# Column means summed in PSUM by accumulating matmuls in the norm statistics, with a later load of the convolution weights and a shorter warm-up

A Trainium2 kernel in Tile, reviewed for correctness before it was run.

## The reference

~~~python
import jax, jax.numpy as jnp
from jax import lax
import numpy as np
D_MODEL = 1024
BATCH = 1
SEQ = 512
DEPTH = 2
DEC_BATCH = 8
DEC_SEQ = 16
PAST_LEN = 512
CHUNK = 64
LEFT_CHUNKS = 8
BAND_LEFT = LEFT_CHUNKS * CHUNK
BAND = BAND_LEFT + CHUNK
N_HEADS = 16
HEAD_DIM = D_MODEL // N_HEADS
CONV_WIDTH = 31
CONV_HIST = CONV_WIDTH - 1
FFN_HIDDEN = -(-8 * D_MODEL // (3 * 256)) * 256
REL_CLIP = 128
N_REL = 2 * REL_CLIP + 1
N_A_LAYERS = DEPTH // 2
N_B_LAYERS = DEPTH - N_A_LAYERS
EPS = 1e-6
NEG_INF = -1e30
kernel_name = "yoco_conformer_chunk_band_attention_stream_step"
def rms_norm(x, g):
    xf = x.astype(jnp.float32)
    y = xf * lax.rsqrt(jnp.mean(xf * xf, axis=-1, keepdims=True) + EPS)
    return (y * g.astype(jnp.float32)).astype(x.dtype)
def layer_norm(x, g, b):
    xf = x.astype(jnp.float32)
    mu = jnp.mean(xf, axis=-1, keepdims=True)
    var = jnp.mean(jnp.square(xf - mu), axis=-1, keepdims=True)
    y = (xf - mu) * lax.rsqrt(var + EPS)
    return (y * g.astype(jnp.float32) + b.astype(jnp.float32)).astype(x.dtype)
def swiglu_ffn(h, g, w_in, w_out):
    a, b = jnp.split(rms_norm(h, g) @ w_in, 2, axis=-1)
    return h + (jax.nn.silu(a) * b) @ w_out
def conv_module(h, hist, g, w_pw1, b_pw1, w_dw, b_dw, ln_g, ln_b, w_pw2, b_pw2):
    a, gate = jnp.split(rms_norm(h, g) @ w_pw1 + b_pw1, 2, axis=-1)
    glu = a * jax.nn.sigmoid(gate)
    full = jnp.concatenate([hist.astype(glu.dtype), glu], axis=1)
    y = lax.conv_general_dilated(
        full, w_dw[:, None, :].astype(full.dtype), window_strides=(1,), padding="VALID",
        dimension_numbers=("NWC", "WIO", "NWC"), feature_group_count=D_MODEL) + b_dw
    y = jax.nn.silu(layer_norm(y, ln_g, ln_b))
    return h + y @ w_pw2 + b_pw2, full[:, -CONV_HIST:]
def rel_bias_band(table, n_q, n_k, left):
    dist = jnp.arange(n_q)[:, None] + left - jnp.arange(n_k)[None, :]
    idx = jnp.clip(dist, -REL_CLIP, REL_CLIP) + REL_CLIP
    return table[:, idx].astype(jnp.float32)
def band_attention_prompt(q, k, v, table):
    B, T, H, Dh = q.shape
    nc = T // CHUNK
    scale = HEAD_DIM ** -0.5
    pad = ((0, 0), (BAND_LEFT, 0), (0, 0), (0, 0))
    kp = jnp.pad(k, pad)
    vp = jnp.pad(v, pad)
    bias = rel_bias_band(table, CHUNK, BAND, BAND_LEFT)
    q_chunks = q.reshape(B, nc, CHUNK, H, Dh).transpose(1, 0, 2, 3, 4)
    def one_chunk(args):
        c, q_blk = args
        start = c * CHUNK
        k_blk = lax.dynamic_slice_in_dim(kp, start, BAND, axis=1)
        v_blk = lax.dynamic_slice_in_dim(vp, start, BAND, axis=1)
        s = jnp.einsum("bqhd,bkhd->bhqk", q_blk, k_blk).astype(jnp.float32) * scale + bias
        valid = (start - BAND_LEFT + jnp.arange(BAND)) >= 0
        s = jnp.where(valid[None, None, None, :], s, NEG_INF)
        p = jax.nn.softmax(s, axis=-1).astype(v_blk.dtype)
        return jnp.einsum("bhqk,bkhd->bqhd", p, v_blk)
    out = lax.map(one_chunk, (jnp.arange(nc), q_chunks))
    return out.transpose(1, 0, 2, 3, 4).reshape(B, T, H * Dh)
def band_attention_sample(q, k_all, v_all, table):
    B, S, H, Dh = q.shape
    W = k_all.shape[1] - S
    scale = HEAD_DIM ** -0.5
    bias = rel_bias_band(table, S, W + S, W)
    s = jnp.einsum("bqhd,bkhd->bhqk", q, k_all).astype(jnp.float32) * scale + bias
    p = jax.nn.softmax(s, axis=-1).astype(v_all.dtype)
    return jnp.einsum("bhqk,bkhd->bqhd", p, v_all).reshape(B, S, H * Dh)
def run_trunk(x, conv_hist, past_k, past_v,
              norm_conv, w_pw1, b_pw1, w_dw, b_dw, ln_g, ln_b, w_pw2, b_pw2,
              norm_kv, w_kv, norm_attn, w_q, w_o, rel_bias,
              norm_ffn, w_ffn_in, w_ffn_out, norm_final):
    B, T, _ = x.shape
    h = x
    new_hist = []
    k = v = None
    for l in range(DEPTH):
        if l < N_A_LAYERS:
            h, st = conv_module(h, conv_hist[l], norm_conv[l], w_pw1[l], b_pw1[l], w_dw[l],
                                b_dw[l], ln_g[l], ln_b[l], w_pw2[l], b_pw2[l])
            new_hist.append(st)
        else:
            if l == N_A_LAYERS:
                k, v = jnp.split(rms_norm(h, norm_kv) @ w_kv, 2, axis=-1)
                k = k.reshape(B, T, N_HEADS, HEAD_DIM)
                v = v.reshape(B, T, N_HEADS, HEAD_DIM)
            j = l - N_A_LAYERS
            q = (rms_norm(h, norm_attn[j]) @ w_q[j]).reshape(B, T, N_HEADS, HEAD_DIM)
            if past_k is None:
                o = band_attention_prompt(q, k, v, rel_bias[j])
            else:
                o = band_attention_sample(q, jnp.concatenate([past_k.astype(k.dtype), k], axis=1),
                                          jnp.concatenate([past_v.astype(v.dtype), v], axis=1),
                                          rel_bias[j])
            h = h + o @ w_o[j]
        h = swiglu_ffn(h, norm_ffn[l], w_ffn_in[l], w_ffn_out[l])
    return rms_norm(h, norm_final), jnp.stack(new_hist, axis=0), k, v
def setup_inputs(seed: int = 0) -> dict:
    key = jax.random.key(seed)
    ks = jax.random.split(key, 32)
    D, F, HD = D_MODEL, FFN_HIDDEN, N_HEADS * HEAD_DIM
    cache_rows = min(BAND_LEFT, PAST_LEN)
    def nrm(k, shape, scale):
        return jax.random.normal(k, shape, jnp.float32) * scale
    return {
        "x_prompt": nrm(ks[0], (BATCH, SEQ, D), 1.0),
        "x_sample": nrm(ks[1], (DEC_BATCH, DEC_SEQ, D), 1.0),
        "cache_conv": nrm(ks[2], (N_A_LAYERS, DEC_BATCH, CONV_HIST, D), 0.5),
        "cache_k": nrm(ks[3], (DEC_BATCH, cache_rows, N_HEADS, HEAD_DIM), 1.0),
        "cache_v": nrm(ks[4], (DEC_BATCH, cache_rows, N_HEADS, HEAD_DIM), 1.0),
        "norm_conv": 1.0 + nrm(ks[5], (N_A_LAYERS, D), 0.01),
        "w_pw1": nrm(ks[6], (N_A_LAYERS, D, 2 * D), D ** -0.5),
        "b_pw1": nrm(ks[7], (N_A_LAYERS, 2 * D), 0.01),
        "w_dw": nrm(ks[8], (N_A_LAYERS, CONV_WIDTH, D), CONV_WIDTH ** -0.5),
        "b_dw": nrm(ks[9], (N_A_LAYERS, D), 0.01),
        "ln_g": 1.0 + nrm(ks[10], (N_A_LAYERS, D), 0.01),
        "ln_b": nrm(ks[11], (N_A_LAYERS, D), 0.01),
        "w_pw2": nrm(ks[12], (N_A_LAYERS, D, D), D ** -0.5),
        "b_pw2": nrm(ks[13], (N_A_LAYERS, D), 0.01),
        "norm_kv": 1.0 + nrm(ks[14], (D,), 0.01),
        "w_kv": nrm(ks[15], (D, 2 * HD), D ** -0.5),
        "norm_attn": 1.0 + nrm(ks[16], (N_B_LAYERS, D), 0.01),
        "w_q": nrm(ks[17], (N_B_LAYERS, D, HD), D ** -0.5),
        "w_o": nrm(ks[18], (N_B_LAYERS, HD, D), HD ** -0.5),
        "rel_bias": nrm(ks[19], (N_B_LAYERS, N_HEADS, N_REL), 0.2),
        "norm_ffn": 1.0 + nrm(ks[20], (DEPTH, D), 0.01),
        "w_ffn_in": nrm(ks[21], (DEPTH, D, 2 * F), D ** -0.5),
        "w_ffn_out": nrm(ks[22], (DEPTH, F, D), F ** -0.5),
        "norm_final": 1.0 + nrm(ks[23], (D,), 0.01),
    }
def reference(x_prompt, x_sample, cache_conv, cache_k, cache_v,
              norm_conv, w_pw1, b_pw1, w_dw, b_dw, ln_g, ln_b, w_pw2, b_pw2,
              norm_kv, w_kv, norm_attn, w_q, w_o, rel_bias,
              norm_ffn, w_ffn_in, w_ffn_out, norm_final):
    weights = (norm_conv, w_pw1, b_pw1, w_dw, b_dw, ln_g, ln_b, w_pw2, b_pw2,
               norm_kv, w_kv, norm_attn, w_q, w_o, rel_bias,
               norm_ffn, w_ffn_in, w_ffn_out, norm_final)
    B, T, _ = x_prompt.shape
    zero_hist = jnp.zeros((N_A_LAYERS, B, CONV_HIST, D_MODEL), x_prompt.dtype)
    y_prompt, conv_prompt, k_full, v_full = run_trunk(x_prompt, zero_hist, None, None, *weights)
    keep = min(BAND_LEFT, T)
    k_prompt = k_full[:, T - keep:]
    v_prompt = v_full[:, T - keep:]
    y_sample, conv_sample, k_sample, v_sample = run_trunk(x_sample, cache_conv, cache_k, cache_v, *weights)
    return (y_prompt, y_sample, conv_prompt, conv_sample, k_prompt, v_prompt, k_sample, v_sample)
_drawn_inputs = setup_inputs
def setup_inputs(seed=0):
    import zlib
    import numpy as np
    out = dict(_drawn_inputs(seed))
    spreads = {}
    factors = {'norm_conv': 5.064,
     'b_pw1': 5.259,
     'b_dw': 3.99,
     'ln_g': 7.641,
     'ln_b': 7.876,
     'b_pw2': 4.632,
     'norm_kv': 23.48,
     'norm_attn': 33.34,
     'rel_bias': 10.666,
     'norm_ffn': 6.19,
     'norm_final': 33.823,
     'cache_k': 4.098,
     'cache_v': 8.0}
    for name, (base, spread) in spreads.items():
        noise = np.random.default_rng([zlib.crc32(name.encode()), seed]).standard_normal(out[name].shape)
        drawn = base * np.exp(spread * noise) if base else spread * noise
        out[name] = __import__('jax').numpy.asarray(drawn.astype(out[name].dtype))
    for name, factor in factors.items():
        out[name] = (out[name] * factor).astype(out[name].dtype)
    return out
~~~

## The kernel before

This version passed the check below.

Parts that the change does not touch are left out, as marked.

~~~python
from contextlib import ExitStack, contextmanager, nullcontext
import concourse.bass as bass
import concourse.tile as tile
from concourse import mybir
from concourse._compat import with_exitstack
from concourse.masks import make_identity
F32 = mybir.dt.float32
F32R = mybir.dt.float32r
I32 = mybir.dt.int32
AF = mybir.ActivationFunctionType
ALU = mybir.AluOpType
PSUM = bass.MemoryType.PSUM
P = 128
D = 1024
KT = D // P
F = 2816
FT = F // P
H = 16
NP = H // 2
DH = 64
T = 512
NB = 8
SB = 16
W = 31
HIST = W - 1
SEG = HIST + SB
NSC = NB * SEG
NPC = HIST + T + 2
RELW = 384
NT = T + NB * SB
EPS = 1e-6
NEG = -1e30
MEAN_AT, SPREAD_AT, STATS1_AT = 4, 6, 1
GR = ((0, 256), (256, 384))
GS = ((0, 320), (320, 320))
FP = 6, 5
LSUM, YORD = (6, KT), (0, 1, 6, 2, 3, 7, 4, 5)
WARM_END = 5
HP = 2000
CUT, LCUT = 8, (7, 7)
GAPS, GAPS1 = (1, 12, 2), (5, 3, 12, 4)
POOLED = 14, 21, 26, W
# ... lines 43 to 45 left out
SQ = 'aaaaaaaa'
NB1 = 2
CVT = 4
HA = T + NB * SB - 320 - NB * SB
NXA, NXB = NB * SEG + HIST + HA, HIST + 320
SSQ = 'avavavaa'
SCUT = 8
CB, QB = 7, 1
NSTD = 3
NH = NT // 2
X11, X21, XT2, XT1, XT3, XT4, X22 = range(7)
NCH, CW = 3, 6
HIX = {X11: 0, X21: 1, XT1: 2, XT2: 3, XT3: 4, X22: 5, XT4: 6}
QORD = """50' a0 a1 10' 50" 10" 20 60' 30' 51' 60" 30" 51" 70 11 21 40 61 31 52 71 12 22 41 62 32 53 72
          13 23 42 63 33"""
BO = ["A f4 s0 s1 w f3 b00 f1 b01 f1 b02 f1 b10 f1 b11 f1 b12 f1 t0 f1 t1 f1 n0 f1 n1 f1 c0 c1 P f1 d0 f1 d1 f*"] * 8
BO[1] = BO[6] = "A f4 s0 s1 w f4 b00 f2 b01 f1 b02 f1 b10 f1 b11 f1 b12 f2 t0 f1 t1 f1 n0 f1 n1 c0 c1 P e0 e1"
BO[7] = "A f2 s0 s1 f2 w f3 b00 f1 b01 b02 f1 b10 f1 b11 b12 f1 t0 f1 t1 f1 n0 n1 c0 c1 P f1 e0 e1 f*"
FILL = 20, 19, 28, 27, 28, 20, 19, 16
SETS = "k1 v1 k2 k3 o0 k4 v2 k5 o1 k6 v3 k7 o2"
LAG = 1
SSQ1 = 'aaaaaaaa'
WARM = 30, 9, 5, 0
LNO = ((0, 1, 4, 5, 6, 3, 2, 7), (0, 1, 4, 2, 3, 5, 6, 7))
PLAN = ("a0 y x1 b0 b1 q0 dp1s0 c2 ds1p2 D3 C4 S3 q3 C5 E6 u S4 A4 F6 u k ds2 B4 E7 e S5 A5 F7 f k k k S6 A6 "
        "p S7 A7 n s0 m w1")
HELD, HELD2 = {(2, 0): 8}, {(2, 0): 18}
V_NCONV, V_BPW1, V_BDW, V_LNG, V_LNB, V_BPW2 = 0, 8, 24, 32, 40, 48
V_NKV, V_NATT, V_NFFN, V_NFIN, V_N = 56, 64, 72, 88, 96
V_DW, V_DW4, V_NDW = 0, KT * W, KT * W + KT * 32
@with_exitstack
def tile_trunk(ctx, tc, xT, vecs, hist, w_pw1, w_pw2, w_in0, w_out0, w_os0, w_in1, w_out1, w_os1,
               w_kq, w_v, w_o, rel, kc, vc, y_out, convp_out, convs_out, k_out, v_out):
    nc = tc.nc
    cst = ctx.enter_context(tc.tile_pool(name="cst", bufs=1))
    wp = ctx.enter_context(tc.tile_pool(name="wp", bufs=2))
    early = tps = ExitStack()
    xp = early.enter_context(tc.tile_pool(name="xp", bufs=1))
    w2 = early.enter_context(tc.tile_pool(name="w2", bufs=2, space=PSUM))
# ... lines 85 to 89 left out
    mm = tps.enter_context(tc.tile_pool(name="mm0", bufs=4, space=PSUM))
    tp = tps.enter_context(tc.tile_pool(name="tp0", bufs=2))
# ... lines 92 to 94 left out
    def mmt(n=512):
        return mm.tile([P, n], F32, tag="mm", name=nm("mm"))
    def w2t():
        return w2.tile([P, 1024], F32, tag="w2", name=nm("w2"))
    h = cst.tile([P, KT, NT], F32, name="h", tag="h")
    norm_end = {"xh": [], "n": [], "t": None}
    def load_x(g):
        g0, n = gr[g]
        for k in range(0, KT, 2):
            norm_end["x"] = nc.sync.dma_start(h[:, k:k + 2, g0:g0 + n], xT[g][:, k:k + 2, :]).ins
    load_x(0)
    vec = cst.tile([P, V_N], F32, name="vec", tag="vec")
    nc.scalar.dma_start(vec, vecs[:, 0:V_N])
    ident = cst.tile([P, P], F32, name="ident", tag="ident")
    make_identity(nc, ident)
    mhalf = cst.tile([P, 4], F32, name="mhalf", tag="mhalf")
    nc.gpsimd.memset(mhalf, -0.5)
    onec = cst.tile([P, 1], F32, name="onec", tag="onec")
    nc.gpsimd.memset(onec, 1.0 / D)
    hb1 = cst.tile([P, 2 * KT], F32, name="hb1", tag="hb1")
    nc.vector.tensor_scalar(out=hb1, in0=vec[:, V_BPW1:V_BPW1 + 2 * KT], scalar1=0.5,
# ... lines 116 to 124 left out
    def warm(n):
        pt = mmt()
        for _ in range(n):
            end = nc.tensor.matmul(pt[:, 0:P], ident, ident, start=True, stop=True)
        return end.ins
    def wsplit(src, k, n, parts=1, pool=0, cuts=1, gains=None, late=False, ties=()):
        raw = wp.tile([P, 2048], F32, tag="raw", name=nm("raw"))
        hi = wp.tile([P, 2048], F32R, tag="whi", name=nm("whi"))
        lo = wp.tile([P, 2048], F32R, tag="wlo", name=nm("wlo"))
        sz = k * n
        if parts > 1:
            nc.sync.dma_start(raw[:, :sz].rearrange("p (m c) -> p m c", m=parts), src)
        else:
            src = src if len(src.shape) == 2 else src.rearrange("p m c -> p (m c)")
            for i in range(cuts):
                a, b = sz * i // cuts, sz * (i + 1) // cuts
                with behind(norm_end["x"]) if cuts > 2 else nullcontext():
                    nc.sync.dma_start(raw[:, a:b], src[:, a:b])
        if gains is not None:
            for a, b, gain in gains:
# ... lines 145 to 168 left out
    def new_xs(g):
        n = gr[g][1]
        return (xp.tile([P, KT, n], F32R, tag=f"xh{g}", name=nm("xh")),
                xp.tile([P, KT, n], F32R, tag=f"xl{g}", name=nm("xl")))
    def mm3(ps, wts, xs, first=True, stop=True):
        last = len(wts) - 1
        for i, ((wh, wl), (xh, xl)) in enumerate(zip(wts, xs)):
            nc.tensor.matmul(ps, wh, xh, start=(first and i == 0), stop=False)
            nc.tensor.matmul(ps, wl, xh, start=False, stop=False)
            end = nc.tensor.matmul(ps, wh, xl, start=False, stop=(stop and i == last))
        return end
    def square(s, n, eng="a", q=None):
        if q is None:
            q = tp.tile([P, tw[0]], F32, tag=sqt[0], name=nm("sq"))
# ... lines 183 to 188 left out
    def tiles(n):
        return [min(t, n - P) for t in range(0, n, P)]
    mean_end = [None]
    def colmean(st, pieces, n, cut, tag, eng=nc.gpsimd, accp=None, late=(KT, None)):
        nt = len(tiles(n))
        srcs = []
        prev = acc = None
        for i, s in enumerate(pieces[:cut]):
# ... lines 197 to 199 left out
            if acc is None:
                acc = accp or tp.tile([P, tw[0]], F32, tag=sqt[1], name=nm("acc"), bufs=sqt[2])
            with tc.issue_after(late[1]) if i >= late[0] else nullcontext():
                norm_end["acc"] = eng.tensor_tensor(out=acc[:, :n], in0=prev, in1=s(),
                                                    op=ALU.add).ins
            prev = acc[:, :n]
        if prev is not None:
            srcs.append(lambda: prev)
        srcs += pieces[cut:]
        w = len(srcs)
        for k, f in enumerate(srcs):
            s = f()
            for t, a in enumerate(tiles(n)):
                mean_end[0] = nc.tensor.matmul(st[:, 512 + t * w + k:513 + t * w + k], s[:, a:a + P],
                                               onec, start=True, stop=True).ins
        r = tp.tile([P, 4], F32, tag=tag, name=nm(tag))
        if w > 1:
            nc.vector.tensor_reduce(out=r[:, :nt],
                                    in_=st[:, 512:512 + nt * w].rearrange("p (t k) -> p t k", k=w),
                                    op=ALU.add, axis=mybir.AxisListType.X)
            return r, r[:, :nt]
        return r, st[:, 512:512 + nt]
    norm_spread, cover = [None], []
    def spread(st, r, n, ins=False):
        for t, a in enumerate(tiles(n)):
            end = nc.tensor.matmul(st[:, a:a + P], r[:, t:t + 1].to_broadcast([P, P]), ident,
                                   start=True, stop=True)
        norm_spread[0] = end.ins
        return end.ins if ins else st[:, :n]
    def rsqrt(y, v):
        u = tp.tile([P, 4], F32, tag="rsu", name=nm("rsu"))[:, :y.shape[-1]]
# ... lines 231 to 238 left out
    def rstd_bc(pieces, n, engs=SQ, cut=CUT, r2=None, eng=nc.gpsimd, newton=False,
                accp=None, sqs=None, hook=None):
        st = w2t()
        nt = len(tiles(n))
        r, v = colmean(st, [lambda s=s, e=e, i=i: square(s, n, e, sqs and sqs[i])
                         for i, (s, e) in enumerate(zip(pieces, engs))], n,
                       cut, "rst", eng, accp)
        norm_end["rst"] = nc.vector.tensor_scalar(out=r[:, :nt], in0=v, scalar1=EPS, scalar2=None,
                                                  op0=ALU.add).ins
        if r2 is None:
            r2 = tp.tile([P, 4], F32, tag="rst2", name=nm("rst2"))
        if newton:
            rsqrt(r2[:, :nt], r[:, :nt])
        else:
            norm_end["pow"] = nc.gpsimd.tensor_tensor(out=r2[:, :nt], in0=r[:, :nt],
                                                      in1=mhalf[:, :nt], op=ALU.pow).ins
        if hook:
            hook()
# ... lines 257 to 261 left out
    def rms(g, gain, engs=SQ, cut=CUT, eng=nc.gpsimd, hold=None, hook=None):
# ... lines 263 to 265 left out
        xh, xl = new_xs(g)
        if WARM[2 + g]:
            with behind(norm_spread[0]):
                warm(WARM[2 + g])
        for k in range(KT):
            t = hold() if hold and k < 2 else tp.tile([P, tw[0]], F32, tag="n1", name=nm("n1"),
# ... lines 272 to 277 left out
    def rms_late(g, gain, engs=SQ, cut=CUT):
        n = gr[g][1]
        xh, xl = new_xs(g)
        for k in range(KT):
            src = hp(g, k)
            if gain is not None:
                t = tp.tile([P, tw[0]], F32, tag="n1", name=nm("n1"), bufs=NB1)
# ... lines 285 to 288 left out
        rt = cst.tile([P, 4], F32, tag=f"rt{g}", name=nm("rt"))
# ... lines 290 to 292 left out
        b = xp.tile([P, n], F32, tag=f"bc{g}", name=nm("bc"))
# ... lines 294 to 297 left out
    def ffn(l, w_in, w_out, w_os, tail, hf, lead=(), b0=None, last_sum=()):
        nonlocal w2, mm, tp
        def fpool(name, bufs, **kw):
            return hf.enter_context(tc.tile_pool(name=f"{name}{l}", bufs=bufs, reuse_waits="tile",
                                                 **kw))
        xo = fpool("xo", 1)
        XH, XL = [None] * 7, [None] * 7
        def new_x(i):
            for t, v in ("H", XH), ("L", XL):
                v[i] = xo.tile([P, 4, NH], F32R, name=nm(f"X{t}{i}"), tag=f"X{t}{i}")
# ... lines 308 to 310 left out
        mm = fpool("mm2", 6, space=PSUM)
        tp = fpool("tp1", 2)
        wx = fpool("wx", 2)
        lead, put_end = list(lead), [None, None]
# ... lines 315 to 317 left out
        hpf = hs.enter_context(tc.tile_pool(name="hpf", bufs=1, reuse_waits="tile"))
# ... lines 319 to 321 left out
        def two(i, dt=F32R):
            return hpf.tile([P, 2, NH], dt, tag=f"d{i}", name=nm("hid"))
        def one(i, dt=F32R):
            return hpf.tile([P, NH], dt, tag=f"o{i}", name=nm("hid"))
# ... lines 326 to 331 left out
        def wraw():
            return wp.tile([P, 2048], F32, tag="raw", name=nm("raw"))
        wbig = [[wp.tile([P, 2048], F32R, tag="w" + t, name=nm("w" + t)) for t in ("hi", "lo")]
                for _ in range(2)]
        slots = [(wx.tile([P, 512], F32R, tag=f"shi{i}", name=nm("shi"), bufs=1),
                  wx.tile([P, 512], F32R, tag=f"slo{i}", name=nm("slo"), bufs=1), 0)
# ... lines 338 to 340 left out
        def slot():
            turn[0] += 1
            hi, lo, o = slots[(turn[0] - 1) % len(slots)]
            return (hi, lo), o
        def w_std(src, small):
# ... lines 346 to 351 left out
            for i in range(0, 2048, 1024):
                nc.sync.dma_start(raw[:, i:i + 1024], src[:, i:i + 1024])
                with tc.high_priority(offset=HP):
                    n = 512 if small else 1024
# ... lines 356 to 359 left out
        def w_seven(src, out=False, first=(), rest=(), late=(), soon=()):
            n = src.shape[-1] // 4
            raw, ws = wraw(), {}
            s1 = wx.tile([P, 512], F32, tag="s1", name=nm("s1"))[:, :n]
# ... lines 364 to 394 left out
        def keep(tag, pt):
            t = tp.tile([P, NH], F32, tag=tag, name=nm(tag))
# ... lines 397 to 405 left out
        def std(ws, half, sink, second=None):
# ... lines 407 to 411 left out
            t = tp.tile([P, NH], F32, tag="t1", name=nm("t1"))
# ... lines 413 to 427 left out
        def combined(HH, HL, kp, second, held, neg, early=None):
# ... lines 429 to 436 left out
            def sink(half, a, b):
                if early is not None and half == 0:
                    t = early
                else:
                    tag = f"B{half}{int(second)}"
                    t = tp.tile([P, NH], F32, tag=tag, name=nm(tag), bufs=1)
# ... lines 443 to 573 left out
        HH, HL = {}, {}
# ... lines 575 to 579 left out
        for jj in range(NSTD):
            wstd.append(w_std(w_in[jj], jj == 0))
            std(wstd[jj], 0, sinks[jj],
                norm_spread[0] if jj == 2 else jj == 1 and b0 is None and mean_end[0])
            if jj == (b0 is not None):
                with tc.high_priority(offset=HP):
# ... lines 586 to 592 left out
        with tc.high_priority(offset=HP):
            xsub(x11, x11, x12)
            xput(XT1, x11)
            xsub(x11, x11, x22, True)
            xput(XT2, x11)
            xsub(x12, x22, x12)
            xput(XT3, x12)
            xsub(x21, x11, x21, True)
        for jj in range(NSTD):
            std(wstd[jj], 1, sinks[jj])
# ... lines 603 to 608 left out
        for c in range(NCH):
            for jj in range(NSTD if c == 0 else 0, CW):
                if jj % 2 == 0:
                    held = [None] * 3
                if jj == NSTD and c == 0:
                    held = helds[1]
                after = seven(w_in[CW * c + jj], combined(HH, HL, jj // 2, jj % 2, held, True),
                              after)
            after = out_chunk(c, HH, HL, after)
            HH, HL = {}, {}
# ... lines 619 to 624 left out
        for m0 in (0, 4):
            raw, w = wraw(), wbig[m0 // 4]
            nc.sync.dma_start(raw.rearrange("p (m c) -> p m c", m=4),
                              w_out[m0:m0 + 4].rearrange("m p c -> p m c"))
            with tc.high_priority(offset=HP):
# ... lines 630 to 646 left out
        def spare(i):
            t = xo.tile([P, 4, NH], F32, name=nm("spare"), tag=f"XH{i}")
# ... lines 649 to 651 left out
    cp = cv.enter_context(tc.tile_pool(name="cp", bufs=1))
    dr = cv.enter_context(tc.tile_pool(name="dr", bufs=2, space=bass.MemoryType.DRAM))
    dwv = cp.tile([P, V_NDW], F32, name="dwv", tag="dwv")
    def load_hist(c0, c1):
        nc.sync.dma_start(gs[:, c0:c1], hist[:, c0:c1])
    def dcol(i):
        return dwv[:, i:i + 1]
    gall = cp.tile([P, KT, NSC + NPC], F32, name="gall", tag="gall")
    gs = gall[:, :, 0:NSC].rearrange("p k (s w) -> p k s w", w=SEG)
# ... lines 661 to 663 left out
    i4 = cst.tile([P, 32], F32, name="i4", tag="i4")
# ... lines 665 to 667 left out
    y = [cp.tile([P, KT, NH], F32, name=f"y{g}", tag=f"y{g}") for g in range(2)]
    pws = {}
    def first():
        with behind(mean_end[0]):
            warm(WARM[1])
        pws[0] = wsplit(w_pw1[0], 16, P, cuts=4, pool=PL1[0],
                        ties=[(norm_end["sq"], norm_end[e]) for e in ("acc", "acc", "rst", "rst")])
    with tc.issue_after(warm(WARM[0])), tc.high_priority(offset=2 * HP):
        xs = [rms(0, V_NCONV, SSQ, SCUT, nc.vector, hook=first), None]
    pws[1] = wsplit(w_pw1[1], 16, P, cuts=4, pool=PL1[1],
                    ties=(norm_end["sq"], norm_end["n"][3], norm_end["pow"]))
    load_hist(0, 2)
    nc.scalar.dma_start(dwv, vecs[:, V_N:])
    def w4t():
        return cp.tile([P, 1024], F32, tag="w4", name=nm("w4"), bufs=3)
    glu_end, gate_end, conv_end, sum_end, store_end, read_end, tap_end, mul_end = (
        [None] for _ in range(8))
    def glu(c, g, wh, wl, mid=None):
        glu_(c, g, wh, wl, mid)
        if g == 0:
            nc.sync.dma_start(convs_out[:, c], gs[:, c])
    def glu_(c, g, wh, wl, mid):
        n = gr[g][1]
# ... lines 691 to 704 left out
        with tc.high_priority(offset=HP):
            cover.clear()
            t = tp.tile([P, tw[0]], F32, tag="t1", name=nm("t1"))
            glu_end[0] = nc.scalar.activation(out=t[:, :n], in_=ps[1], func=AF.Tanh, scale=0.5,
                                              bias=hb1[:, KT + c:KT + c + 1]).ins
            a = tp.tile([P, tw[0]], F32, tag="t2", name=nm("t2"))
# ... lines 711 to 760 left out
    def pool_taps(c, acc, js):
        for j in js:
            wj = dcol(V_DW + c * W + j)
            pr = acc if j == 0 else cp.tile([P, T], F32, tag="cvt", name=nm("cvt"), bufs=CVT)
# ... lines 765 to 768 left out
    def conv_pool(c):
        acc = cp.tile([P, T], F32, tag="ca", name=nm("ca"))
# ... lines 771 to 774 left out
    def conv_load(c):
        w4 = w4t().rearrange("p (a b) -> p a b", a=32)
        nc.gpsimd.tensor_tensor(
            out=w4, in0=i4[:, None, :].to_broadcast([P, 32, 32]),
            in1=dwv[:, V_DW4 + 32 * c:V_DW4 + 32 * c + 32].unsqueeze(2).to_broadcast([P, 32, 32]),
            op=ALU.mult)
        return w4
    def conv_shift(c, tag, c0, n, late=False):
        nt = NXA if tag == "a" else NXB
        sc = dr.tile([P, nt], F32, tag="s" + tag, name=nm("s" + tag), bufs=3)[:, 0:n]
        store_end[0] = nc.sync.dma_start(sc, gall[:, c, c0:c0 + n]).ins
        return (lambda: conv_read(sc, tag, n, nt)) if late else conv_read(sc, tag, n, nt)
    def conv_read(sc, tag, n, nt):
        x4 = cp.tile([P, 4, nt], F32, tag="x" + tag, name=nm("x" + tag), bufs=2)
        for s in range(4):
            read_end[0] = nc.sync.dma_start(x4[32 * s:32 * s + 32, :, 0:n - s],
                                            sc[:, s:n].rearrange("(q p) w -> p q w", q=4)).ins
        return x4
    def conv_pe(c, part):
# ... lines 794 to 796 left out
        for tg in range(8):
            r = 96 if tg == 7 else P
            for q in range(4):
# ... lines 800 to 804 left out
                else:
                    mv = xb[0:r, q, 4 * tg:4 * tg + n]
                conv_end[0] = nc.tensor.matmul(pt[32 * q:32 * q + 32, 0:n], w4[0:r, 4 * tg + q, :],
                                               mv, start=(tg == 0), stop=(tg == 7)).ins
            yield
        o = {"S": 0, "A": NB * SB, "B": NH}[part]
        to_y(c, o, n, pt, func=AF.Identity, bias=col(V_BDW, c))
    def conv_ln(g, after=None):
# ... lines 813 to 818 left out
        if v is not r:
            nc.vector.tensor_copy(r[:, :len(tiles(n))], v)
        conv_end[0] = mean_end[0]
        yield
        end = spread(mu, r, n, True)
        for c in order:
            nc.vector.tensor_tensor(out=y[g][:, c, :], in0=y[g][:, c, :], in1=mu[:, :n],
                                    op=ALU.subtract)
        sq = xp.tile([P, KT, n], F32, tag="xl1", name=nm("sql"))
        conv_end[0] = end
        st = w2t()
        for i, c in enumerate(order):
# ... lines 831 to 834 left out
        if g == 0:
            with tc.issue_after(norm_end["sq"]):
                nc.scalar.activation(out=tp.tile([P, 4], F32, tag="mst", name=nm("pre"))[:, :1],
# ... lines 838 to 841 left out
        r, v = colmean(st, [lambda: prev], n, 1, "rst", nc.vector)
        nt = len(tiles(n))
        sum_end[0] = nc.vector.tensor_scalar(out=r[:, :nt], in0=v, scalar1=EPS, scalar2=None,
                                             op0=ALU.add).ins
        r2 = tp.tile([P, 4], F32, tag="rst2", name=nm("rst2"))
        nc.gpsimd.tensor_tensor(out=r2[:, :nt], in0=r[:, :nt], in1=mhalf[:, :nt], op=ALU.pow)
        conv_end[0] = mean_end[0]
        yield
        conv_end[0] = spread(st, r2, n, True)
        bc = st[:, :n]
        z = new_xs(g)
        with tc.high_priority(offset=HP * (1 - g)):
            for c in range(KT):
                yc = y[g][:, c, :]
                mul_end[0] = nc.vector.tensor_tensor(out=yc, in0=yc, in1=bc, op=ALU.mult).ins
                s = cp.tile([P, T], F32, tag="cvt", name=nm("cvt"), bufs=CVT)[:, :n]
# ... lines 858 to 915 left out
    def step(op, arg):
# ... lines 917 to 923 left out
            pws[c + 1] = wsplit(w_pw1[c + 1], 16, P)
            load_hist(c, c + 1)
            glu(c, 0, *w)
            glu(c, 1, *w)
        elif op == "y":
            load_x(1)
        elif op == "x":
            def mid(some):
                def hook():
                    with tc.issue_after(mean_end[0]):
                        cover[:] = [some()]
                with behind(norm_end["xh"][2], norm_end["pow"]):
                    xs[1] = rms(1, V_NCONV, SSQ1, 8, hold=w4t, hook=hook)
            glu(1, 0, *pws[1], mid=mid)
        elif op in "CDEF":
            if op != "F":
# ... lines 940 to 944 left out
                if op == "E" and c + 1 < KT:
                    with behind(gate_end[0], glu_end[0]):
                        pws[c + 1] = pws[c + 1]()
                read = conv_shift(c, "a", 0, NSC if op == "D" else NXA, True)
                if c + 2 == KT:
                    pws[KT, 0] = wsplit(w_pw2[0], 16, P, late=True)
                    with tc.issue_after(store_end[0]):
                        pws[KT, 1] = wsplit(w_pw2[1], 16, P, late=True)
                x4s[c] = [w4, read(), None]
                with tc.issue_after(store_end[0]):
                    nc.sync.dma_start(convs_out[:, c], gs[:, c])
            if op != "E":
                glu(c, 1, *pws[c])
                if op != "D":
                    x4s[c][2] = conv_shift(c, "b", NSC + HA, NXB, c + 1 == KT)
        elif op == "d":
            chains, copy = conv([(int(arg[i + 1]), int(arg[i] == "p"))
                                 for i in range(0, len(arg), 2)])
            copies.append(copy)
            conv_taps(chains, HELD)
# ... lines 965 to 991 left out
        elif op == "s":
            nc.sync.dma_start(convp_out, gp[:, :, T:T + HIST])
        elif op == "p":
            with tc.issue_after(conv_end[0]):
# ... lines 996 to 1014 left out
    bw = ctx.enter_context(tc.tile_pool(name="bw", bufs=1)).tile([P, NH], F32, name="bw", tag="bw")
# ... lines 1016 to 1023 left out
    op_ = early.enter_context(tc.tile_pool(name="op", bufs=1, reuse_waits="tile"))
    xp = early.enter_context(tc.tile_pool(name="xp1", bufs=1, reuse_waits="tile"))
    w2 = early.enter_context(tc.tile_pool(name="w2c", bufs=2, space=PSUM, reuse_waits="tile"))
    mm = tps.enter_context(tc.tile_pool(name="mm3", bufs=4, space=PSUM, reuse_waits="tile"))
    tp = tps.enter_context(tc.tile_pool(name="tp2", bufs=2, reuse_waits="tile"))
# ... lines 1029 to 1031 left out
    am = at.enter_context(tc.tile_pool(name="am", bufs=2, space=PSUM))
    mm = at.enter_context(tc.tile_pool(name="mm1", bufs=2, space=PSUM))
    def amt():
        return am.tile([P, 512], F32, tag="am", name=nm("am"))
    sp = at.enter_context(tc.tile_pool(name="sp", bufs=2))
    ap = at.enter_context(tc.tile_pool(name="ap", bufs=1))
    qbd = []
    for i in range(2):
        q = ap.tile([P, NB, 2, SB], F32, name=f"qbd{i}", tag=f"qbd{i}")
        nc.gpsimd.memset(q, 0.0)
        qbd.append(q)
    t256 = cst.tile([P, H], F32, name="t256", tag="t256")
    L = P * RELW
    nc.sync.dma_start(t256, bass.AP(tensor=rel.tensor, offset=rel.offset, ap=[[0, P], [L, H]]))
    BP = ap.tile([P, 2, 512], F32, name="BP", tag="BP")
    nc.gpsimd.memset(BP[:, :, 0:256], 0.0)
    Sn = ap.tile([P, 640], F32, name="Sn", tag="Sn")
    nc.gpsimd.memset(Sn[:, 576:640], 0.0)
    PN = ap.tile([P, P], F32, name="PN", tag="PN")
    nc.gpsimd.memset(PN[0:64, :], 0.0)
    BS = ap.tile([P, 576], F32, name="BS", tag="BS")
    nc.gpsimd.memset(BS[:, 0:384], 0.0)
    nc.gpsimd.memset(BS[:, 512:576], NEG)
    ts_ = cst.tile([P, NP], F32, name="t256s", tag="t256s")
    for b in range(4):
        for hh in range(2):
            r0 = b * 32 + hh * 16
            nc.sync.dma_start(ts_[r0:r0 + 16, :],
                              bass.AP(tensor=rel.tensor, offset=rel.offset + hh * L,
                                      ap=[[0, 16], [2 * L, NP]]))
    def bias_load(p):
        for hh in range(2):
            hd = 2 * p + hh
            nc.sync.dma_start(BP[:, hh, 256:512],
                              bass.AP(tensor=rel.tensor, offset=rel.offset + hd * L + 127,
                                      ap=[[RELW - 1, P], [1, 256]]))
            nc.gpsimd.tensor_scalar(out=BP[:, hh, 256:512], in0=BP[:, hh, 256:512],
# ... lines 1069 to 1071 left out
        bt = ap.tile([P, 160], F32, tag="bt", name=nm("bt"), bufs=1)
# ... lines 1073 to 1086 left out
    GKQ = [((2 * k + t) * P, (2 * k + t + 1) * P, col(base, k))
           for t, base in enumerate((V_NKV, V_NATT)) for k in range(KT)]
    GV = [(k * 256, (k + 1) * 256, col(V_NKV, k)) for k in range(KT)]
    SOFF = {3: 0, 2: 512, 0: 896, 1: 1024}
    POFF = (0, 512, 1024, 896)
    def softmax_rows(S, mx, sm, tiles):
        k = len(tiles)
        nb = ap.tile([P, 4], F32, tag="nb", name=nm("nb"), bufs=3)
# ... lines 1095 to 1100 left out
        rs = ap.tile([P, 4], F32, tag="rs", name=nm("rs"), bufs=3)
# ... lines 1102 to 1115 left out
    def proj_kq(p):
        wh, wl = wsplit(w_kq[p], 16, P, gains=GKQ)
        kt = op_.tile([P, NT], F32, tag="kt", name=nm("kt"), bufs=2)
        qt = op_.tile([P, NT], F32, tag="qt", name=nm("qt"), bufs=QB)
# ... lines 1120 to 1136 left out
    def proj_v(r):
        wh, wl = wsplit(w_v[r], 8, 256, gains=GV)
        VT = ap.tile([P, 5, 256], F32, tag="vt", name=nm("vt"), bufs=2)
# ... lines 1140 to 1168 left out
    PARTS = (0, 3, 6, 8)
    def pieces(w, src, gains):
        raw, hi, lo = (wp.tile([P, 2048], F32 if t == "raw" else F32R, tag=t, name=nm(t))
# ... lines 1172 to 1187 left out
    def set_kq(p, w):
        wh, wl = w
        kt = op_.tile([P, NT], F32, tag="kt", name=nm("kt"), bufs=2)
        qt = op_.tile([P, NT], F32, tag="qt", name=nm("qt"), bufs=QB)
# ... lines 1192 to 1213 left out
    def set_v(r, w):
        wh, wl = w
        VT = ap.tile([P, 5, 256], F32, tag="vt", name=nm("vt"), bufs=2)
# ... lines 1217 to 1275 left out
    ORD = (3, 2, 0, 1)
    def heads_split(p):
        ts = [ap.tile([P, 512], F32R, tag=t, name=nm(t)) for t in ("KH", "KL", "QH", "QL")]
# ... lines 1279 to 1284 left out
    def heads(ts):
        KH, KL, QH, QL = ts
# ... lines 1287 to 1302 left out
    def head_a(p, hh, pss):
        S = sp.tile([P, 1280], F32, tag="S", name=nm("S"))
        mx = ap.tile([P, 4], F32, tag="mx", name=nm("mx"), bufs=3)
        sm = ap.tile([P, 4], F32, tag="sm", name=nm("sm"), bufs=3)
# ... lines 1307 to 1333 left out
    def pair_c(p, PTs):
        VT = vts[p // 2]
# ... lines 1336 to 1345 left out
    def samp_load(p, u):
        cache = []
        for src in (kc[p, u], vc[p, u].rearrange("p b k d -> p b (k d)")):
            for i in range(2):
                t = ap.tile([P, 2, 512], F32, tag="cache", name=nm("cache"), bufs=CB)
# ... lines 1351 to 1353 left out
    def samp_a(p, u, st, KC, VC):
# ... lines 1355 to 1362 left out
        S = ap.tile([P, 576], F32, tag="Ss", name=nm("Ss"), bufs=1) if u else Sn
        mx = ap.tile([P, 4], F32, tag="mx", name=nm("mx"), bufs=3)
        sm = ap.tile([P, 4], F32, tag="sm", name=nm("sm"), bufs=3)
# ... lines 1366 to 1368 left out
    def samp_b(u, S):
# ... lines 1370 to 1374 left out
        PT = ap.tile([P, 512], F32, tag="PTs", name=nm("PTs"), bufs=2)
        def rest():
            tn = amt()
            step_end[0] = nc.tensor.transpose(tn[:, 0:P], S[:, 512 - v0:640 - v0], ident).ins
            pn = PN if u else ap.tile([P, P], F32, tag="PM", name=nm("PM"), bufs=1)
# ... lines 1380 to 1383 left out
    def samp_c(p, u, PTs, S, rs, VC):
        v0 = 64 * u
        PT, pn = PTs
        VT = vts[p // 2]
# ... lines 1388 to 1398 left out
        def rest(tile):
            tr = tile()
            step_end[0] = nc.tensor.transpose(tr[:, 0:P], os_, ident).ins
            trv = tr[:, 0:P].rearrange("p (b h q) -> p b h q", b=4, h=2)
            for hh in range(2):
# ... lines 1404 to 1409 left out
    def halves(r, tiles, adds):
        wh, wl = wsplit(w_o[r], 16, P)
        for g0 in (0, NH):
            for m in range(KT):
                pt = tiles[m % len(tiles)]()
                half_end[0] = mm3(
                    pt[:, :NH], [(wh[:, (k * 8 + m) * P:(k * 8 + m + 1) * P],
# ... lines 1417 to 1429 left out
    for p in range(NP):
        if p < NP - 1:
            oT[p] = (op_.tile([P, NT], F32R, tag="ohi", name=nm("ohi"), bufs=3),
                     op_.tile([P, NT], F32R, tag="olo", name=nm("olo"), bufs=3))
        else:
            oT[p] = (op_.tile([P, NT], F32, tag="kt", name=nm("ohi"), bufs=2).bitcast(F32R),
                     op_.tile([P, NT], F32, tag="qt", name=nm("olo"), bufs=QB).bitcast(F32R))
        ha, sa, pt, ps, left[0] = {}, {}, {}, {}, FILL[p]
        cache = [samp_load(p, u) for u in range(2)]
        for op in BO[p].split():
# ... lines 1440 to 1447 left out
            if op == "w":
                spare_w2[0] = True
                continue
            i = int(op[1]) if len(op) > 1 else None
            with pe(), tc.high_priority(offset=HP):
                if op[0] == "A":
# ... lines 1454 to 1457 left out
                    pt = {hh: sp.tile([P, 1280], F32, tag="PT", name=nm("PT")) for hh in range(2)}
# ... lines 1459 to 1479 left out
    with tc.high_priority(offset=HP):
        sqs = xp.tile([P, KT, 384], F32, tag="xl1", name=nm("sqs")).rearrange("p a n -> p (a n)")
# ... lines 1482 to 1489 left out
    with tc.issue_after(half_end[0]), tc.high_priority(offset=HP):
        st, nt = w2t(), len(tiles(NH))
        for t, c in enumerate(tiles(NH)):
            end = nc.tensor.matmul(st[:, 512 + t:513 + t], acc[:, c:c + P], onec, start=True,
                                   stop=True)
        eps_end = nc.vector.tensor_scalar(out=r[:, 0:nt], in0=st[:, 512:512 + nt], scalar1=EPS,
                                          scalar2=None, op0=ALU.add).ins
        nc.gpsimd.tensor_tensor(out=r[:, 4:4 + nt], in0=r[:, 0:nt], in1=mhalf[:, :nt], op=ALU.pow)
    for i in range(MEAN_AT, SPREAD_AT):
        with tc.issue_after(end.ins):
            next(fin)
    with tc.issue_after(half_end[0]), tc.high_priority(offset=HP):
        end = spread(st, r[:, 4:8], NH, True)
        nc.scalar.activation(out=bw, in_=st[:, :NH], func=AF.Copy)
    for i in range(SPREAD_AT, KT):
        with tc.issue_after(end):
            next(fin)
    next(fin, None)
# ... lines 1508 to 1517 left out
    def fill():
        pt = mmt()
        for _ in range(WARM_END):
            end = nc.tensor.matmul(pt[:, 0:P], ident, ident, start=True, stop=True)
        return end.ins
    def squares(g):
        n = GR[g][1]
# ... lines 1525 to 1534 left out
                sq[g].append(q)
    def sums(g, st):
        ts = tiles(GR[g][1])
        srcs = [acc[g]] + sq[g]
        for i, q in enumerate(srcs):
            for t, c in enumerate(ts):
                end = nc.tensor.matmul(st[:, 384 + len(srcs) * t + i:385 + len(srcs) * t + i],
                                       q[:, c:c + P], onec, start=True, stop=True)
        r = tp.tile([P, 8], F32, tag="rs8", name=nm("rs8"))
        m, k = r[:, 0:len(ts)], len(srcs)
        v = st[:, 384:384 + len(ts)]
        if k > 1:
            nc.vector.tensor_reduce(out=m, in_=st[:, 384:384 + len(ts) * k].rearrange(
                "p (t k) -> p t k", k=k), op=ALU.add, axis=mybir.AxisListType.X)
            v = m
        nc.vector.tensor_scalar(out=m, in0=v, scalar1=EPS, scalar2=None, op0=ALU.add)
        nc.gpsimd.tensor_tensor(out=r[:, 4:4 + len(ts)], in0=m, in1=mhalf[:, :len(ts)], op=ALU.pow)
        rs[g] = r[:, 4:8]
        return end.ins
    def spreads(g, st):
        n = GR[g][1]
        bcs[g] = st[:, :n]
        sb = mmt()
        spread(st, rs[g], n)
        end = spread(sb, rs[g], n, True)
        nc.scalar.activation(out=bsb[g], in_=sb[:, :n], func=AF.Copy)
        return end
    def scaled(g):
        g0, n = GR[g]
        for k in range(KT):
# ... lines 1565 to 1571 left out
            if g and k % 2:
                nc.sync.dma_start(y_out[:, k - 1:k + 1, g0:g0 + n], h[:, k - 1:k + 1, g0:g0 + n])
        if not g:
            for i, k in enumerate(YORD):
                eng = nc.scalar if i % 2 else nc.sync
                eng.dma_start(y_out[:, k, g0:g0 + n], h[:, k, g0:g0 + n])
    acc, bsb, bcs, sq, rs = {}, {}, {}, {}, {}
# ... lines 1579 to 1602 left out
def kernel(**inputs):
# ... lines 1604 to 1612 left out
    xp = feat(a["x_prompt"].reshape(T, D))
    xT = np.concatenate([xs, xp], axis=2)
    def vcol(v):
        return v.reshape(-1, P).T
    dw4 = np.concatenate([a["w_dw"][0], np.zeros((1, D), np.float32)], axis=0)
    vecs = np.concatenate(
        [vcol(a[n]) for n in ("norm_conv", "b_pw1", "b_dw", "ln_g", "ln_b", "b_pw2", "norm_kv",
                              "norm_attn", "norm_ffn", "norm_final")]
        + [a["w_dw"][0].T.reshape(KT, P, W).transpose(1, 0, 2).reshape(P, KT * W)]
        + [dw4.reshape(8, 4, KT, 4, 32).transpose(1, 4, 2, 0, 3).reshape(P, KT * 32)], axis=1)
    hist = a["cache_conv"][0].transpose(2, 0, 1).reshape(KT, P, NB, HIST).transpose(1, 0, 2, 3)
    hist = np.concatenate([hist, np.zeros((P, KT, NB, SB), hist.dtype)], axis=3)
    t = mtiles(a["w_pw1"][0], KT)
    w_pw1 = np.stack([t[:KT], t[KT:]], axis=2).reshape(KT, P, 2048)
    t = mtiles(a["w_pw2"][0], KT)
    w_pw2 = t.reshape(KT // 2, 2, P, KT * P).transpose(0, 2, 1, 3).reshape(KT // 2, P, 2048)
    ffn = []
    for l in range(2):
        t = mtiles(a["w_ffn_in"][l], KT)
        t = np.stack([t[:FT], t[FT:]], axis=2).reshape(FT, P, 2, 2, 512)
        ffn.append(np.stack([t[:, :, 0, 1], t[:, :, 0, 0], t[:, :, 1, 0], t[:, :, 1, 1]], axis=2)
                   .reshape(FT, P, 2048))
        t = mtiles(a["w_ffn_out"][l], FT)
# ... lines 1636 to 1641 left out
    wq = mtiles(a["w_q"][0], KT)
    w_kq = np.stack([wk, wq], axis=3).reshape(NP, P, 2048)
    w_v = a["w_kv"][:, D:].reshape(KT, P, 4, 256).transpose(2, 1, 0, 3).reshape(4, P, 2048)
    w_o = a["w_o"][0].reshape(4, 2, P, D).transpose(0, 2, 1, 3).reshape(4, P, 2048)
    idx = np.clip(255 - np.arange(RELW), -128, 128) + 128
    rel = np.repeat(a["rel_bias"][0][:, idx][:, None], P, axis=1)
    ck = a["cache_k"].reshape(2, 4, T, NP, P).transpose(3, 0, 4, 1, 2)
    cv = a["cache_v"].reshape(2, 4, 4, P, NP, P).transpose(4, 0, 3, 1, 2, 5)
    ins = {"xa": xT[:, :, :NH], "xb": xT[:, :, NH:], "vecs": vecs, "hist": hist,
           "w_pw1": w_pw1, "w_pw2": w_pw2, "w_in0": ffn[0], "w_out0": ffn[1], "w_os0": ffn[2],
           "w_in1": ffn[3], "w_out1": ffn[4], "w_os1": ffn[5], "w_kq": w_kq, "w_v": w_v, "w_o": w_o, "rel": rel, "ck": ck, "cv": cv}
# ... lines 1653 to 1657 left out
    ai = {k: nc.dram_tensor("in_" + k, v.shape, mybir.dt.from_np(v.dtype),
                            kind="ExternalInput").ap() for k, v in ins.items()}
    ao = {k: nc.dram_tensor("out_" + k, s, F32, kind="ExternalOutput").ap()
          for k, s in outs.items()}
    with tile.TileContext(nc, schedule_with_timeline_sim=True) as tc:
        tile_trunk(tc, (ai["xa"], ai["xb"]), ai["vecs"], ai["hist"], ai["w_pw1"], ai["w_pw2"],
                   ai["w_in0"], ai["w_out0"], ai["w_os0"], ai["w_in1"], ai["w_out1"],
                   ai["w_os1"], ai["w_kq"], ai["w_v"],
# ... lines 1666 to 1683 left out
~~~

## The change

The change shortens the chain that produces the normalization statistics. Each token tile's partial column sums used to go to separate PSUM columns and be folded by a VectorE `tensor_reduce`. They now accumulate on the TensorEngine in one column per tile, and the epsilon add reads that column directly. The depthwise weights `dwv` load from the sync queue after the second half of x, and the opening warm-up drops from 30 to 24 matmuls.

~~~diff
--- before.py
+++ after.py
@@ -64,9 +64,9 @@
 FILL = 20, 19, 28, 27, 28, 20, 19, 16
 SETS = "k1 v1 k2 k3 o0 k4 v2 k5 o1 k6 v3 k7 o2"
 LAG = 1
 SSQ1 = 'aaaaaaaa'
-WARM = 30, 9, 5, 0
+WARM = 24, 9, 5, 0
 LNO = ((0, 1, 4, 5, 6, 3, 2, 7), (0, 1, 4, 2, 3, 5, 6, 7))
 PLAN = ("a0 y x1 b0 b1 q0 dp1s0 c2 ds1p2 D3 C4 S3 q3 C5 E6 u S4 A4 F6 u k ds2 B4 E7 e S5 A5 F7 f k k k S6 A6 "
         "p S7 A7 n s0 m w1")
 HELD, HELD2 = {(2, 0): 8}, {(2, 0): 18}
@@ -205,21 +205,15 @@
             prev = acc[:, :n]
         if prev is not None:
             srcs.append(lambda: prev)
         srcs += pieces[cut:]
-        w = len(srcs)
         for k, f in enumerate(srcs):
             s = f()
             for t, a in enumerate(tiles(n)):
-                mean_end[0] = nc.tensor.matmul(st[:, 512 + t * w + k:513 + t * w + k], s[:, a:a + P],
-                                               onec, start=True, stop=True).ins
-        r = tp.tile([P, 4], F32, tag=tag, name=nm(tag))
-        if w > 1:
-            nc.vector.tensor_reduce(out=r[:, :nt],
-                                    in_=st[:, 512:512 + nt * w].rearrange("p (t k) -> p t k", k=w),
-                                    op=ALU.add, axis=mybir.AxisListType.X)
-            return r, r[:, :nt]
-        return r, st[:, 512:512 + nt]
+                mean_end[0] = nc.tensor.matmul(st[:, 512 + t:513 + t], s[:, a:a + P], onec,
+                                               start=k == 0, stop=k == len(srcs) - 1,
+                                               skip_group_check=True).ins
+        return tp.tile([P, 4], F32, tag=tag, name=nm(tag)), st[:, 512:512 + nt]
     norm_spread, cover = [None], []
     def spread(st, r, n, ins=False):
         for t, a in enumerate(tiles(n)):
             end = nc.tensor.matmul(st[:, a:a + P], r[:, t:t + 1].to_broadcast([P, P]), ident,
@@ -676,9 +670,8 @@
         xs = [rms(0, V_NCONV, SSQ, SCUT, nc.vector, hook=first), None]
     pws[1] = wsplit(w_pw1[1], 16, P, cuts=4, pool=PL1[1],
                     ties=(norm_end["sq"], norm_end["n"][3], norm_end["pow"]))
     load_hist(0, 2)
-    nc.scalar.dma_start(dwv, vecs[:, V_N:])
     def w4t():
         return cp.tile([P, 1024], F32, tag="w4", name=nm("w4"), bufs=3)
     glu_end, gate_end, conv_end, sum_end, store_end, read_end, tap_end, mul_end = (
         [None] for _ in range(8))
@@ -926,8 +919,9 @@
             glu(c, 0, *w)
             glu(c, 1, *w)
         elif op == "y":
             load_x(1)
+            nc.sync.dma_start(dwv, vecs[:, V_N:])
         elif op == "x":
             def mid(some):
                 def hook():
                     with tc.issue_after(mean_end[0]):
@@ -1537,18 +1531,14 @@
         ts = tiles(GR[g][1])
         srcs = [acc[g]] + sq[g]
         for i, q in enumerate(srcs):
             for t, c in enumerate(ts):
-                end = nc.tensor.matmul(st[:, 384 + len(srcs) * t + i:385 + len(srcs) * t + i],
-                                       q[:, c:c + P], onec, start=True, stop=True)
+                end = nc.tensor.matmul(st[:, 384 + t:385 + t], q[:, c:c + P], onec, start=i == 0,
+                                       stop=i == len(srcs) - 1, skip_group_check=True)
         r = tp.tile([P, 8], F32, tag="rs8", name=nm("rs8"))
-        m, k = r[:, 0:len(ts)], len(srcs)
-        v = st[:, 384:384 + len(ts)]
-        if k > 1:
-            nc.vector.tensor_reduce(out=m, in_=st[:, 384:384 + len(ts) * k].rearrange(
-                "p (t k) -> p t k", k=k), op=ALU.add, axis=mybir.AxisListType.X)
-            v = m
-        nc.vector.tensor_scalar(out=m, in0=v, scalar1=EPS, scalar2=None, op0=ALU.add)
+        m = r[:, 0:len(ts)]
+        nc.vector.tensor_scalar(out=m, in0=st[:, 384:384 + len(ts)], scalar1=EPS, scalar2=None,
+                                op0=ALU.add)
         nc.gpsimd.tensor_tensor(out=r[:, 4:4 + len(ts)], in0=m, in1=mhalf[:, :len(ts)], op=ALU.pow)
         rs[g] = r[:, 4:8]
         return end.ins
     def spreads(g, st):
~~~

## The check

The check is the build for the chip, then a run in the instruction-level simulator with its race detector on. The run must end, and the outputs must be finite and agree with the reference within bounds. The ways it can end:

A. it passes
B. a data race: two accesses to the same memory (SBUF, PSUM or DRAM) that nothing orders, a PSUM bank conflict among them
C. a semaphore race: a wait that different increments can meet, or an increment or clear that is not ordered with a wait and can change what the wait sees
D. deadlock or hang: instructions wait on each other for ever, whether the build finds the cycle, the simulator stops, or the run times out
E. NaN or inf turns up in an output or on the way
F. wrong values: finite, but they differ from the reference by more than the check allows
G. a read of memory that was never written or still holds another tile's data, or an access out of bounds
H. the build refuses the kernel: no space, an operand or instruction that the hardware rules do not allow, or a check of the builder such as low-precision accumulation
I. the chip stops the program with an error

## The review, before the run

**Least trusted place: the interleaved accumulation groups in `colmean` and `sums`.** The source loop is outside and the tile loop inside. Every tile opens its own group with `start=k == 0` (in `sums`, `start=i == 0`). The output columns `st[:, 512 + t:513 + t]` are neighbours in one 2 KiB bank, on all four quadrants.

The Trainium skill's PSUM page says a matmul that opens a group clears the written-bits of the whole bank over the quadrants it writes. Data stays, but a later non-start write overwrites wherever the bit is clear. The old code was safe because every matmul was `start=True, stop=True` into its own column, so nothing accumulated.

**`sums(0, st)`.**
- `LSUM = (6, KT)` points to `srcs = [acc] + two squares`, so three sources. The body of `squares` is not shown.
- `GR[0] = (0, 256)` gives tiles 0 and 128.
- i=0, t=0 starts and writes column 384 with the six-tile sum.
- i=0, t=1 starts, clears the bank's bits including column 384's, and writes 385.
- i=1, t=0 does not start and finds its bit clear. It overwrites, so the six-tile sum is lost.
- i=1, t=1 finds its bit set and adds.
- i=2 adds in both columns.

Column 385 is right. Column 384 holds two of eight channel tiles, about a quarter of the mean square. After `pow` with -0.5 the scale is about 2 times too large. Columns 0 to 127 are the sample tokens, since `xT` is concatenated from `xs, xp`. `y_sample` therefore comes out near double.

**`conv_ln` mean.**
- `LCUT = (7, 7)` points to one accumulated source plus the eighth piece, so w=2.
- `tiles(320)` is 0, 128, 192.
- The starts for t=1 and t=2 clear the earlier columns' bits. At k=1, columns 512 and 513 are overwritten with the eighth piece alone, and only column 514 adds.
- After `spread`, tokens 192 to 319 of each half get the right mean and tokens 0 to 191 do not.

The true mean is small beside the deviation, so this error is milder, but it passes into everything downstream.

`skip_group_check=True` silences a check on such groups. It does not change the bits. Opening the bank only on the first matmul (`k == 0 and t == 0`) would have worked, since the other columns would then find clear bits and overwrite.

**Calls with one source are unaffected.** The `rms` calls shown use `SCUT = 8` or `8`, and `CUT` is 8. The second `colmean` in `conv_ln` passes one piece with cut 1. Each column is then written once.

**Finite values.** All overwritten sums are finite, and the sums of squares stay positive before EPS and `pow`. No NaN is expected.

**Unwritten `r`.** `colmean` now always returns an unwritten `r`. `rstd_bc` writes it with `tensor_scalar(out=r[:, :nt], in0=v...)`. `conv_ln` writes it with `tensor_copy(r..., v)` because `v is not r`. `rms_late` with the default cut already had the one-source form. Safe.

**Ordering.** The matmuls are in program order on one engine. Tile orders the PSUM reads by VectorE after them, and `mean_end` still names the last matmul. The later `spread` into the same bank in `sums` follows the statistics through `rs[g]`.

**Operands.** `tensor_scalar` takes one PSUM input, and VectorE may read PSUM. The `pow` on GpSimd reads only SBUF tiles.

**`dwv` load.** It moves to op "y", the second item of `PLAN`. The visible readers `pool_taps` and `conv_load` belong to convolution steps that should follow it. The body of op "a" is hidden, which leaves a small doubt. The load has no dependency that could block the sync queue.

**`WARM`.** Six fewer dummy matmuls affect only timing.

Chances: A 7%, B 1%, C 0.5%, D 1.5%, E 1%, F 85%, G 2%, H 2%, I 0%.

Forecast: F.

## The result

The version gave wrong values.

~~~text
output 0 (1, 512, 1024): relative error 5.386e-01 (under 2e-2 is asked for); farthest at (0, 272, 969): -134.44964599609375 for -19.55571937561035
output 1 (8, 16, 1024): relative error 1.393e+00 (under 2e-2 is asked for); farthest at (1, 5, 608): -285.13739013671875 for -65.20123291015625
output 2 (1, 1, 30, 1024): relative error 5.409e-07 (under 2e-2 is asked for); farthest at (0, 0, 8, 924): 11.484915733337402 for 11.484931945800781
output 3 (1, 8, 30, 1024): relative error 5.379e-07 (under 2e-2 is asked for); farthest at (0, 7, 29, 18): 6.287525653839111 for 6.2874884605407715
output 4 (1, 512, 16, 64): relative error 1.081e-01 (under 2e-2 is asked for); farthest at (0, 279, 15, 52): 7.888974189758301 for 28.122716903686523
output 5 (1, 512, 16, 64): relative error 1.079e-01 (under 2e-2 is asked for); farthest at (0, 377, 15, 59): -17.975608825683594 for -35.12944793701172
output 6 (8, 16, 16, 64): relative error 1.524e-01 (under 2e-2 is asked for); farthest at (7, 8, 9, 24): -24.485870361328125 for -41.81333923339844
output 7 (8, 16, 16, 64): relative error 1.533e-01 (under 2e-2 is asked for); farthest at (3, 3, 10, 39): -18.974336624145508 for -2.773566961288452
~~~

## Why

**The lines at fault.** The fault is the start flag in two loops that keep several accumulation groups open in one PSUM bank. In `colmean` the matmul into `st[:, 512 + t:513 + t]` carries `start=k == 0`. In `sums` the matmul into `st[:, 384 + t:385 + t]` carries `start=i == 0`. The source loop is outside and the tile loop inside, so every tile opens its group before any tile adds its second source.

The Trainium skill's PSUM page says that an opening matmul clears the written-bits, not the data, of the whole bank on the quadrants it writes. Each output here covers all 128 partitions. A later tile's start therefore clears the bits of the earlier tiles' columns. The next source's matmul then overwrites those columns instead of adding.

**LayerNorm mean.** With two sources and `tiles(320)` = 0, 128, 192:
- At k=0 the columns 512, 513 and 514 each start. Only 514 keeps its bit.
- At k=1 the columns 512 and 513 are overwritten by the eighth channel tile alone, and 514 adds.
- `spread` then gives tokens 0 to 191 of each half a wrong mean. Its third slice rewrites 192 to 255 correctly.

Sample tokens are positions 0 to 127 and the prompt follows. All sample tokens are wrong, and so are prompt tokens 0–63 and 192–383, which is half the prompt.

The positions in the tool's message fit this, though any other `colmean` call with several sources over the same 320 tokens would hit the same tokens:
- The farthest K and V elements of the prompt lie at tokens 279 and 377, both in the wrong range.
- The prompt errors 0.1081 and 0.1079 are about 0.71 of the sample errors 0.1524 and 0.1533. That is the square root of one half, as expected if the relative error is taken over norms; the tool text does not say that it is.

**Final norm.** In `sums` for group 0, with three sources, column 384 loses `acc[0]` and keeps two squares of eight channel tiles. The mean square is about a quarter, so the scale of the sample tokens is about doubled. This comes on top of the damaged trunk, which fits output 1 at 1.393 against output 0 at 5.386e-01.

**What is cleared.** Outputs 2 and 3 agree to about 5e-7. They depend on the first `rms` but not on the LayerNorm, so the one-source form of `colmean` is sound there. The `WARM` cut changes only dummy matmuls. The moved `dwv` load does not explain the pattern: wrong weights would be expected to hurt prompt and sample tokens alike.

**Repair, not run.** No repair is shown. The smallest is to open the bank once: `start=k == 0 and t == 0` in `colmean` and `start=i == 0 and t == 0` in `sums`. The other columns' first writes find clear bits and overwrite, and later ones add. By the rules for the bits this cures the arithmetic, so long as the opening matmul stays the first of them issued into that bank. In `sums`, swapping the two loops would also do, because each column would be finished before the next start. Removing `skip_group_check=True` would not cure anything, since the flag does not change the bits.

**Not settled.** The share of each site in the errors of outputs 0 and 1 is not separated, nor is whether any other caller passes several sources to `colmean`. If the channels are roughly independent, the lost mean is only about 3% of the spread, which looks small for errors of 0.15 in K and V, so another such caller, in a norm whose body is not shown, is possible. The source counts rest on `LCUT` and `LSUM`.

## On a chip

The same loss of partial sums is to be expected on a chip; no chip run is shown. The Trainium skill's PSUM page reports as measured on trn2 that a second opening matmul in the same bank and quadrant makes the first group's next matmul overwrite its partial sum, with no error raised.

## The review in hindsight

The review was right in cause and letter. The deciding step was to write the loop out with the columns numbered: "i=0, t=1 starts, clears the bank's bits including column 384's, and writes 385", then "It overwrites, so the six-tile sum is lost." It did the same for the LayerNorm mean and found that only the last tile's column adds. It also saw that one-source calls are unaffected, which outputs 2 and 3, right to about 5e-7, bear out.

Two smaller points could have gone further. Saying `y_sample` "comes out near double" describes the final norm alone. Doubling a correct result would give a relative error near 1, and the printed 1.393 includes the trunk error as well. The list of wrong tokens also stopped at positions within each half. Mapped to outputs, it would have said in advance that all sample tokens and prompt tokens 0–63 and 192–383 get the wrong mean.

## What to carry to other kernels

When a reduction moves from separate PSUM columns into accumulating matmuls, list the opening matmuls per bank and quadrant in issue order. If one group opens while another in that bank and quadrant still has additions to come, the earlier partial sum is lost. For groups that share a bank and quadrant, check for one of these forms: a single opening matmul there, issued first, with the groups in disjoint columns; or each group finished before the next opens; or, on trn2, the PSUM page's VectorE memset to 0 with no opening matmul at all. Treat a flag that skips a group check as a reason to do this count by hand, because it does not alter how the bits behave.
